# A change to a kernel

A Trainium2 kernel in Tile. Each change is traced through the code before it is run; then its result is given, and at the end why.

## The inputs

From the reference program:

~~~python
D_MODEL = 2048
BATCH = 1
SEQ = 256
DEPTH = 1
HEAD_DIM = 128
ATTN_GROUPS = ((128, 1), (512, 4), (2048, 16))
HEADS_PER_GROUP = 4
N_ATTN_HEADS = HEADS_PER_GROUP * len(ATTN_GROUPS)
ATTN_WIDTH = N_ATTN_HEADS * HEAD_DIM
ATTN_OUT_WIDTH = HEADS_PER_GROUP * HEAD_DIM
ROPE_THETA = 10000.0
POOL_WINDOWS = (2, 4, 8, 16)
POOL_GROUP_DIM = D_MODEL // 8
POOL_WIDTH = len(POOL_WINDOWS) * POOL_GROUP_DIM
N_MEM = 256
MEM_HEADS = 4
MEM_HEAD_DIM = D_MODEL // 8
MEM_WIDTH = MEM_HEADS * MEM_HEAD_DIM
N_BRANCHES = 3
IN_COLS = POOL_WIDTH + 3 * ATTN_WIDTH + MEM_WIDTH + N_BRANCHES * D_MODEL
D_FF = 5632
EPS = 1e-6
NEG = -1e30
kernel_name = "hybrid_gated_pool_dilated_mem_encoder"
_drawn_inputs = setup_inputs
def setup_inputs(seed: int = 0) -> dict:
    key = jax.random.key(seed)
    ks = iter(jax.random.split(key, 32))
    L = DEPTH
    def w(shape, fan_in):
        return jax.random.normal(next(ks), shape, jnp.float32) * fan_in ** -0.5
    def gain(shape):
        return 1.0 + 0.02 * jax.random.normal(next(ks), shape, jnp.float32)
    return {
        "x": jax.random.normal(next(ks), (BATCH, SEQ, D_MODEL), jnp.float32),
        "mem": jax.random.normal(next(ks), (BATCH, N_MEM, D_MODEL), jnp.float32),
        "positions": jnp.broadcast_to(jnp.arange(SEQ, dtype=jnp.int32), (BATCH, SEQ)),
        "ffn1_norm": gain((L, D_MODEL)),
        "ffn1_w_gate": w((L, D_MODEL, D_FF), D_MODEL),
        "ffn1_w_up": w((L, D_MODEL, D_FF), D_MODEL),
        "ffn1_w_down": w((L, D_FF, D_MODEL), D_FF),
        "mix_norm": gain((L, D_MODEL)),
        "w_in": w((L, D_MODEL, IN_COLS), D_MODEL),
        "b_gate": 0.01 * jax.random.normal(next(ks), (L, N_BRANCHES * D_MODEL), jnp.float32),
        "pool_w": w((L, len(POOL_WINDOWS), POOL_GROUP_DIM, POOL_GROUP_DIM), POOL_GROUP_DIM),
        "pool_scale": gain((L, POOL_WIDTH)),
        "mem_norm": gain((L, D_MODEL)),
        "w_mem_kv": w((L, D_MODEL, 2 * MEM_WIDTH), D_MODEL),
        "w_up_pool": w((L, POOL_WIDTH, D_MODEL), POOL_WIDTH),
        "w_up_attn": w((L, ATTN_OUT_WIDTH, D_MODEL), ATTN_OUT_WIDTH),
        "w_up_mem": w((L, MEM_WIDTH, D_MODEL), MEM_WIDTH),
        "w_out": w((L, D_MODEL, D_MODEL), D_MODEL),
        "ffn2_norm": gain((L, D_MODEL)),
        "ffn2_w_gate": w((L, D_MODEL, D_FF), D_MODEL),
        "ffn2_w_up": w((L, D_MODEL, D_FF), D_MODEL),
        "ffn2_w_down": w((L, D_FF, D_MODEL), D_FF),
        "final_norm": gain((D_MODEL,)),
    }
def setup_inputs(seed=0):
    import zlib
    import numpy as np
    out = dict(_drawn_inputs(seed))
    spreads = {}
    factors = {'ffn1_norm': 6.409,
     'mix_norm': 5.801,
     'b_gate': 35.837,
     'pool_scale': 20.088,
     'mem_norm': 35.058,
     'ffn2_norm': 25.261,
     'final_norm': 21.102}
    for name, (base, spread) in spreads.items():
        noise = np.random.default_rng([zlib.crc32(name.encode()), seed]).standard_normal(out[name].shape)
        drawn = base * np.exp(spread * noise) if base else spread * noise
        out[name] = __import__('jax').numpy.asarray(drawn.astype(out[name].dtype))
    for name, factor in factors.items():
        out[name] = (out[name] * factor).astype(out[name].dtype)
    return out
~~~

## The kernel

This version passes the check below. Parts that the changes do not touch are left out, as marked.

~~~python
from contextlib import ExitStack
import numpy as np
import concourse.bass as bass
import concourse.tile as tile
from concourse import mybir
from concourse._compat import with_exitstack
F32 = mybir.dt.float32
F32R = mybir.dt.float32r
BF16 = mybir.dt.bfloat16
I32 = mybir.dt.int32
AF = mybir.ActivationFunctionType
ALU = mybir.AluOpType
AX = mybir.AxisListType
P = 128
S = 256
T = S // P
D = 2048
KB = D // P
DFF = 5632
CW = 512
NCH = D // CW
EPS = 1e-6
NEG = -1e30
HEADS = 4
GROUPS = ((128, 1), (512, 4), (2048, 16))
WINDOWS = (2, 4, 8, 16)
POOLW = 1024
ATTNW = 1536
MEMW = 1024
C_Q = POOLW
C_K = C_Q + ATTNW
C_V = C_K + ATTNW
C_M = C_V + ATTNW
C_G = C_M + MEMW
ROUND = 1.5 * 2.0 ** 23
ROUND_FAR = 1.5 * 2.0 ** 33
WARM = 9
SPREAD = 32
SEVEN = (0, 2, 4, 6)
QUARTERS = {3: (0,), 4: (1,), 5: (2,), 6: (3,)}
STEPS = (0, 1, *sum((((c, c + 1), c + 2) for c in range(9)), ()), (9, 11))
def turn_parts():
    from fractions import Fraction
    pi = Fraction(
        314159265358979323846264338327950288419716939937510582097494459230781640628620899,
        10 ** 80,
    )
    rest = 1 / (2 * pi)
    parts = []
    for bits in (14, 26, 38, 50, 62):
        n = int(rest * 2 ** bits)
        parts.append(float(n) / 2.0 ** bits)
        rest -= Fraction(n, 2 ** bits)
    return parts
@with_exitstack
def tile_encoder_layer(ctx: ExitStack, tc: tile.TileContext, a: dict, out: bass.AP):
    nc = tc.nc
    sb = ctx.enter_context(tc.tile_pool(name="sb", bufs=1))
    ps = ctx.enter_context(tc.tile_pool(name="ps", bufs=1, space=bass.MemoryType.PSUM))
    count = [0]
    def nm(s):
        count[0] += 1
        return f"{s}{count[0]}"
    def slot(shape, dtype=F32, name="slot"):
        return sb.tile(shape, dtype, tag="slot", bufs=14, name=nm(name))
    def lslot():
        return slot([P, 2, 4, S], F32R, "lhs")
    def tmp(shape, name="tmp", dtype=F32):
        return sb.tile(shape, dtype, tag="tmp", bufs=4, name=nm(name))
    def half_tmp(shape, dtype, name):
        return sb.tile(shape, dtype, tag="half", bufs=2, name=nm(name))
    def small(shape, name="sm"):
        return sb.tile(shape, F32, tag="small", bufs=10, name=nm(name))
    def psum(i, shape, name="bank"):
        return ps.tile(shape, F32, tag=f"p{i}", bufs=1, name=nm(name))
    turn = {"acc": 0, "bank": 0}
    def acc_banks(sets=((0, 1), (2, 3))):
        turn["acc"] += 1
        return [psum(i, [P, CW], "acc") for i in sets[turn["acc"] % len(sets)]]
    def bank(shape, among=(4, 5, 6, 7)):
        turn["bank"] += 1
        return psum(among[turn["bank"] % len(among)], shape)
    def split(hi, lo, src, scale=None):
        if scale is None:
            nc.scalar.activation(hi, src, AF.Copy)
            nc.vector.tensor_sub(lo, src, hi.bitcast(F32))
        else:
            nc.scalar.activation(hi, src, AF.Copy, scale=scale)
            nc.vector.scalar_tensor_tensor(lo, src, scale, hi.bitcast(F32), op0=ALU.mult, op1=ALU.subtract)
    def operands():
        return [sb.tile([P, 2, CW], F32R, tag=tag, bufs=4, name=nm(tag)) for tag in ("wh", "wl")]
    def kept(wf, n):
        halves = [operands() for _ in range(2)]
        for i, (wh, wl) in enumerate(halves):
            m = min(2, n - 2 * i)
            split(wh[:, :m], wl[:, :m], wf[:, 2 * i : 2 * i + m])
        return halves
    def weights(w, row, col):
        wf = sb.tile([P, 4, CW], F32, tag="wf", bufs=3, name=nm("wf"))
        nc.sync.dma_start(out=wf, in_=w[col // CW, row // CW].rearrange("p (k c) -> p k c", k=4))
        return kept(wf, 4)
    def pair_weights(w, cols, j, seven, piece=2, beside=()):
        wf = sb.tile([P, 4, CW], F32, tag="wf", bufs=3, name=nm("wf"))
        beside = list(beside)
        halves = [operands() for _ in range(2)] if piece < 2 else None
        for n in range(2):
            block = w[n][cols[n] // CW, j // 2].rearrange("p (k c) -> p k c", k=4)
            for k in range(0, 2, piece):
                if beside:
                    beside.pop(0)()
                r = slice(2 * n + k, 2 * n + k + piece)
                nc.sync.dma_start(out=wf[:, r], in_=block[:, 2 * (j % 2) + k : 2 * (j % 2) + k + piece])
                if piece < 2:
                    wh, wl = halves[n]
                    split(wh[:, k : k + 1], wl[:, k : k + 1], wf[:, r])
        if not seven:
            return halves or kept(wf, 4)
        sums = slot([P, 4, CW], F32, "sums")
        nc.vector.tensor_add(sums[:, 0:2], wf[:, 1:3], wf[:, 3:4].to_broadcast([P, 2, CW]))
        nc.vector.tensor_add(sums[:, 2], sums[:, 0], wf[:, 2])
        nc.vector.tensor_add(sums[:, 3], sums[:, 2], wf[:, 0])
        th, tl = slot([P, 4, CW], F32R, "sumsh"), slot([P, 4, CW], F32R, "sumsl")
        for r in (slice(0, 2), slice(2, 4)):
            nc.scalar.activation(th[:, r], sums[:, r], AF.Copy)
            nc.vector.tensor_sub(tl[:, r], sums[:, r], th[:, r].bitcast(F32))
        return *kept(wf, 3), (th, tl)
    later = []
    pending = set()
    def queue(*work, soon=False):
        later.extend((f, soon) for f in work)
    def pop(ticks):
        due = max([k + 1 for k, (_, soon) in enumerate(later) if soon], default=0)
        n = max(-(-due // ticks), -(-len(later) // SPREAD))
        for _ in range(min(n, len(later))):
            later.pop(0)[0]()
    def flush():
        while later:
            later.pop(0)[0]()
    def gemm(lhs, w, row, col, last=False, sets=((0, 1), (2, 3))):
        parts = acc_banks(sets)
        n = 4 * len(lhs)
        order = []
        for kb in range(0, n, 4):
            order += [[(kb + k, t) for t in range(T)] for k in range(4)]
        if last:
            tail = sum(order[-6:], [])
            order = order[:-6] + [[x for x in tail if x[1] == t] for t in range(T)]
        W = {}
        for pairs in order:
            for kb, t in pairs:
                if kb // 4 not in W:
                    W[kb // 4] = weights(w, row + kb * P, col)
                L = lhs[kb // 4]
                if t == 0 and kb % 4 == 0 and id(L) in pending:
                    flush()
                if t == 0 and kb:
                    pop(n - kb)
                wh, wl = W[kb // 4][kb // 2 % 2]
                k = kb % 4
                hi = L[:, 0, k, t * P : (t + 1) * P]
                lo = L[:, 1, k, t * P : (t + 1) * P]
                nc.tensor.matmul(parts[t], lo, wh[:, k % 2], start=kb == 0, stop=False)
                nc.tensor.matmul(parts[t], hi, wh[:, k % 2], start=False, stop=False)
                nc.tensor.matmul(parts[t], hi, wl[:, k % 2], start=False, stop=kb == n - 1)
        return parts
    SEVEN_PRODUCTS = {
        "q1": (2, 1), "q7": (5, 5), "q5": (4, 4), "q6": (6, 6), "q2": (0, 0), "q4": (1, 7), "q3": (7, 2),
    }
    EIGHT_PRODUCTS = {"q2": (0, 0), "q4": (1, 0), "q3": (0, 1), "q8": (1, 1)}
    BANK = {"q1": 0, "q6": 1, "q7": 2, "q5": 3, "q2": 4, "q4": 5, "q3": 6, "q8": 7}
    def pair_gemm(lhs, w, cols, order, sevens, out, after_seven=(), before=None, pieces=None):
        pop(1)
        Q = {}
        def product(q, lhsh, lhsl, wh, wl, first, final):
            if q not in Q:
                Q[q] = psum(BANK[q], [P, CW], q)
            nc.tensor.matmul(Q[q], lhsl, wh, start=first, stop=False)
            nc.tensor.matmul(Q[q], lhsh, wh, start=False, stop=False)
            nc.tensor.matmul(Q[q], lhsh, wl, start=False, stop=final)
        def block(W, b):
            wh, wl = W[min(b // 2, 2)]
            i = b - 4 if b >= 4 else b % 2
            return wh[:, i], wl[:, i]
        def left_block(j, k, t):
            has, L = lhs[j]
            if has:
                return L[:, 0, 2 * k + t], L[:, 1, 2 * k + t]
            tile, half = L
            tok = slice(t * P, (t + 1) * P)
            return tile[:, 0, 2 * half + k, tok], tile[:, 1, 2 * half + k, tok]
        def steps(j, W):
            if j in sevens:
                L = lhs[j][1]
                for q, (i, b) in SEVEN_PRODUCTS.items():
                    yield q, (L[:, 0, i], L[:, 1, i]), block(W, b)
            else:
                for q, (t, n) in EIGHT_PRODUCTS.items():
                    for k in range(2):
                        yield q, left_block(j, k, t), block(W, 2 * n + k)
        total = {q: 0 for q in BANK}
        for j in order:
            if j in sevens:
                for q in SEVEN_PRODUCTS:
                    total[q] += 1
            else:
                for q in EIGHT_PRODUCTS:
                    total[q] += 2
        uses = {q: 0 for q in BANK}
        left = sum(7 if j in sevens else 8 for j in order)
        for j in order:
            if id(lhs[j]) in pending:
                flush()
            beside = before(j) if before is not None else ()
            W = pair_weights(w, cols, j, j in sevens, pieces(j) if pieces else 2, beside or ())
            for q, left_ops, right_ops in steps(j, W):
                uses[q] += 1
                product(q, *left_ops, *right_ops, uses[q] == 1, uses[q] == total[q])
                left -= 1
                if uses[q] == total[q]:
                    finish(q, Q, out)
                if left:
                    pop(left)
            if j == sevens[-1]:
                queue(*after_seven, soon=True)
    def finish(q, Q, out):
        (c11, c21), (c12, c22) = [[out[n][:, t] for t in range(T)] for n in range(2)]
        if q == "q1":
            nc.scalar.activation(c11, Q["q1"], AF.Copy)
        elif q == "q6":
            Q["v"] = half_tmp([P, CW], F32, "v")
            nc.vector.tensor_sub(Q["v"], Q["q6"], c11)
            nc.vector.tensor_sub(c21, Q["q7"], Q["v"])
            nc.vector.tensor_add(c12, Q["q5"], Q["v"])
            nc.vector.tensor_sub(c22, Q["q5"], c21)
        elif q not in ("q7", "q5"):
            c = {"q2": c11, "q4": c21, "q3": c12, "q8": c22}[q]
            nc.vector.tensor_add(c, Q[q], c)
    one = sb.tile([P, 1], F32, name="one")
    nc.vector.memset(one, 1.0)
    nc.scalar.activation(one, one, AF.Copy)
    idle_in = slot([P, CW], BF16, "idle")
    nc.vector.memset(idle_in, 0.0)
    idle_out = psum(7, [P, CW], "idle")
    for _ in range(WARM):
        nc.tensor.matmul(idle_out, idle_in[:, :P], idle_in, start=True, stop=True)
    gains = sb.tile([P, 4 * KB + 8], F32, name="gains")
    nc.sync.dma_start(out=gains, in_=a["gains"])
    g_ffn1, g_mix, g_mem, g_ffn2 = (gains[:, i * KB : (i + 1) * KB] for i in range(4))
    pool_scale = gains[:, 4 * KB :]
    ident = sb.tile([P, P], F32, name="ident")
    nc.gpsimd.memset(ident, 1.0)
    nc.gpsimd.affine_select(
        out=ident, in_=ident, pattern=[[-1, P]], base=0, channel_multiplier=1, compare_op=ALU.is_equal, fill=0.0
    )
    X = sb.tile([P, T, D], F32, name="X")
    def pair_tiles():
        kept, tiles = [], []
        for j in range(KB // 2):
            if j in SEVEN:
                tiles.append((True, slot([P, 2, 8, P], F32R, "seven")))
            else:
                if len(kept) % 2 == 0:
                    shared = lslot()
                kept.append(j)
                tiles.append((False, (shared, (len(kept) - 1) % 2)))
        return tiles
    def fill_pair(place, src, gain, early=False):
        seven, L = place
        if not seven:
            tile, half = L
            def part(k):
                j = 2 * half + k
                split(tile[:, 0, j], tile[:, 1, j], src()[:, k], gain[:, k : k + 1])
            return [lambda k=k: part(k) for k in range(2)]
        F = tmp([P, 8, P], "blocks")
        def own(k):
            nc.scalar.activation(
                F[:, 2 * k : 2 * k + 2], src()[:, k].rearrange("p (t c) -> p t c", t=T), AF.Copy, scale=gain[:, k : k + 1]
            )
        def sums():
            nc.vector.tensor_sub(F[:, 4], F[:, 3], F[:, 1])
            nc.vector.tensor_sub(F[:, 5], F[:, 2], F[:, 3])
            nc.vector.tensor_sub(F[:, 6], F[:, 2], F[:, 4])
            nc.vector.tensor_sub(F[:, 7], F[:, 0], F[:, 6])
        def parts(r):
            split(L[:, 0, r], L[:, 1, r], F[:, r])
        if early:
            def one(k):
                own(k)
                parts(slice(2 * k, 2 * k + 2))
            return [lambda: one(0), lambda: one(1), sums, lambda: parts(slice(4, 8))]
        return [lambda: own(0), lambda: own(1), sums, lambda: parts(slice(0, 8))]
    def turn_steps(src, half, among, then):
        state = {}
        def one(k, t):
            if not state:
                state["b"] = bank([P, 2, S], among)
            c = (2 * half + k) * P
            nc.tensor.transpose(state["b"][:, k, t * P : (t + 1) * P], src[:, t, c : c + P], ident)
        return [lambda k=k, t=t: one(k, t) for k in range(2) for t in range(T)] + then(lambda: state["b"])
    def turned_lhs(src, among, gain=None):
        L = lslot()
        pending.add(id(L))
        def then(half):
            def part(b, k=slice(0, 2)):
                r = slice(2 * half + k.start, 2 * half + k.stop)
                split(L[:, 0, r], L[:, 1, r], b()[:, k], None if gain is None else gain[:, r])
                if half and k.stop == 2:
                    pending.discard(id(L))
            if gain is None:
                return lambda b: [lambda: part(b)]
            return lambda b: [lambda k=k: part(b, slice(k, k + 1)) for k in range(2)]
        return L, [f for half in range(2) for f in turn_steps(src, half, among, then(half))]
    def turned_pairs(places, n, src, among, gain):
        pieces = []
        for half in range(2):
            place = places[2 * n + half]
            pending.add(id(place))
            g = gain[:, 2 * half : 2 * half + 2]
            pieces += turn_steps(src, half, among, lambda b, place=place, g=g: fill_pair(place, b, g))
            pieces.append(lambda place=place: pending.discard(id(place)))
        return pieces
    def turn_pieces(dst, src):
        to = dst.rearrange("p k (t i c) -> p t k i c", t=T, c=32)
        frm = src.rearrange("p t (k j c) -> p t k j c", j=4, c=32)
        def piece(i):
            for j in range(4):
                nc.vector.transpose(to[32 * j : 32 * j + 32, :, :, i], frm[32 * i : 32 * i + 32, :, :, j])
        return [lambda i=i: piece(i) for i in range(4)]
    def transposed(src, gain=None):
        L = lslot()
        pending.add(id(L))
        y = tmp([P, 4, S], "turned")
        def split_piece(half):
            r = slice(2 * half, 2 * half + 2)
            if gain is None:
                split(L[:, 0, r], L[:, 1, r], y[:, r])
            else:
                for j in range(2 * half, 2 * half + 2):
                    split(L[:, 0, j], L[:, 1, j], y[:, j], gain[:, j : j + 1])
            if half:
                pending.discard(id(L))
        queue(*turn_pieces(y, src))
        queue(*(lambda half=half: split_piece(half) for half in range(2)))
        return L
    def sumsq(ssq, t, n, src):
        junk = half_tmp([P, CW], BF16, "junk")
        nc.scalar.activation(junk, src, AF.Square, accum_out=ssq[:, t, n : n + 1])
    def rstd_tile(nt=T):
        return sb.tile([P, nt], F32, tag="rstd", bufs=4, name=nm("rstd"))
    def rstd_of(ssq, nt=T, r=None):
        if r is None:
            r = rstd_tile(nt)
        v, q = small([P, nt]), small([P, nt])
        nc.vector.reduce_sum(v, ssq, axis=AX.X)
        nc.vector.tensor_scalar(v, v, 1.0 / D, EPS, op0=ALU.mult, op1=ALU.add)
        nc.scalar.activation(q, v, AF.Sqrt)
        nc.vector.reciprocal(r, q)
        nc.vector.tensor_mul(q, r, r)
        nc.vector.tensor_mul(q, q, v)
        nc.vector.tensor_scalar(q, q, -0.5, 1.5, op0=ALU.mult, op1=ALU.add)
        nc.vector.tensor_mul(r, r, q)
        return r
    def late_rstd(ssq):
        r = rstd_tile()
        queue(lambda: rstd_of(ssq, r=r))
        return r
    def ssq_tile():
        return sb.tile([P, T, NCH], F32, tag="ssq", bufs=2, name=nm("ssq"))
    lhs1 = pair_tiles()
    ssq1 = ssq_tile()
    rstd1 = []
    xts = []
    def load_x(j):
        if j % 4 == 0:
            xts.append(slot([P, 8, S], F32, "xt"))
        xt = xts[-1][:, 2 * (j % 4) : 2 * (j % 4) + 2]
        step = 1 if j == 0 else 2
        fill = fill_pair(lhs1[j], lambda: xt, g_ffn1[:, 2 * j : 2 * j + 2], early=j == 0)
        def part(k):
            nc.sync.dma_start(out=xt[:, k : k + step], in_=a["xT"][:, 2 * j + k : 2 * j + k + step, :])
            for f in fill[:1] if step == 1 else fill:
                f()
            del fill[:1]
            if step == 1 and k == 1:
                queue(*fill)
        def rows(q):
            t, half = q // 2, slice((q % 2) * D // 2, (q % 2 + 1) * D // 2)
            nc.sync.dma_start(out=X[:, t, half], in_=a["x"][t * P : (t + 1) * P, half])
            def squares():
                for n in (2 * (q % 2), 2 * (q % 2) + 1):
                    sumsq(ssq1, t, n, X[:, t, n * CW : (n + 1) * CW])
            queue(squares)
        pieces = [lambda k=k: part(k) for k in range(0, 2, step)]
        return pieces + [lambda q=q: rows(q) for q in QUARTERS.get(j, ())]
    def ffn(lhs, rstd, w_gate, w_up, w_down, after_chunk, operand=None, first=None, side={}):
        hT = {}
        turns = []
        def up(c, after_down, before_down):
            nonlocal turns
            opening = c == 0 and first is not None
            kw = dict(before=first, pieces=lambda j: 1 if j == 0 else 2) if opening else {}
            g, u = tmp([P, T, CW], "gate"), tmp([P, T, CW], "up")
            sevens = SEVEN[-1:] if c == 0 else SEVEN[2::2] if c == 1 else SEVEN
            order = (1, 0, 3, 2, 5, 4, 6, 7) if after_down else range(KB // 2)
            pair_gemm(lhs, (w_gate, w_up), (c * CW, c * CW), order, sevens, (g, u), turns, **kw)
            if opening:
                queue(lambda: rstd.append(rstd_of(ssq1)), soon=True)
            def silu(t):
                nc.scalar.activation(g[:, t], g[:, t], AF.Silu, scale=rstd[0][:, t : t + 1])
            def product(t):
                nc.vector.scalar_tensor_tensor(
                    u[:, t], u[:, t], rstd[0][:, t : t + 1], g[:, t], op0=ALU.mult, op1=ALU.mult
                )
            queue(*(lambda t=t, f=f: f(t) for t in range(T) for f in (silu, product)), soon=True)
            hT[c], turns = turned_lhs(u, (4, 5) if before_down else (0, 1))
            if before_down:
                queue(*turns)
                turns = []
        def down(chunks, pieces, final):
            operands = [hT.pop(c) for c in range(*chunks)]
            for n in range(NCH):
                if pieces:
                    queue(*pieces[n], soon=True)
                acc = gemm(operands, w_down, chunks[0] * CW, n * CW, last=final and n == NCH - 1 and first is None)
                def residual(t, n=n, acc=acc):
                    xs = X[:, t, n * CW : (n + 1) * CW]
                    nc.vector.scalar_tensor_tensor(xs, acc[t], 0.5, xs, op0=ALU.mult, op1=ALU.add)
                    if final:
                        after_chunk(n, t)
                queue(*(lambda t=t, f=residual: f(t) for t in range(T)), soon=True)
                if final and operand is not None:
                    operand(n)
        for i, step in enumerate(STEPS):
            if isinstance(step, int):
                up(step, i > 0 and not isinstance(STEPS[i - 1], int), not isinstance(STEPS[i + 1], int))
            else:
                down(step, side.get(i, ()), i == len(STEPS) - 1)
    rope = sb.tile([P, T, 2, P], F32, name="rope")
    H = 64
    def rope_pieces():
        freq = tmp([P, H], "freq")
        pos_i = sb.tile([P, T], I32, name="pos_i")
        pos = small([P, T], "pos")
        work = slot([P, 14, T * H], F32, "angle")
        hi_r = slot([P, T * H], F32R, "hi_r")
        whole = slot([P, 10, T * H], F32, "whole")
        ang, hi, lo, acc = work[:, 10], work[:, 11], work[:, 12], work[:, 13]
        prod = work[:, :10]
        def load():
            nc.sync.dma_start(out=freq, in_=a["freq"])
            nc.sync.dma_start(out=pos_i, in_=a["positions"])
        def angles():
            nc.vector.tensor_copy(pos, pos_i)
            for t in range(T):
                nc.vector.tensor_scalar(ang[:, t * H : (t + 1) * H], freq, pos[:, t : t + 1], None, op0=ALU.mult)
            nc.vector.tensor_copy(hi_r, ang)
            nc.vector.tensor_copy(hi, hi_r.bitcast(F32))
            nc.vector.tensor_sub(lo, ang, hi)
            for i, part in enumerate(turn_parts()):
                nc.vector.tensor_scalar(work[:, i], lo, part, None, op0=ALU.mult)
                nc.vector.tensor_scalar(work[:, 5 + i], hi, part, None, op0=ALU.mult)
        def within(m):
            nc.vector.tensor_scalar(whole, prod, m, -m, op0=ALU.add, op1=ALU.add)
            nc.vector.tensor_sub(prod, prod, whole)
        def wrap(x):
            nc.vector.tensor_scalar(whole[:, 0], x, ROUND, -ROUND, op0=ALU.add, op1=ALU.add)
            nc.vector.tensor_sub(x, x, whole[:, 0])
        def total():
            nc.vector.tensor_add(acc, work[:, 4], work[:, 9])
            wrap(acc)
            for i in (3, 8, 2, 7, 1, 6, 0, 5):
                nc.vector.tensor_add(acc, acc, work[:, i])
                wrap(acc)
        def tables():
            quarter = ang
            nc.vector.tensor_scalar_add(quarter, acc, 0.25)
            wrap(quarter)
            scale = float(np.float32(2 * np.pi))
            for t in range(T):
                c, s = quarter[:, t * H : (t + 1) * H], acc[:, t * H : (t + 1) * H]
                nc.scalar.activation(rope[:, t, 0, :H], c, AF.Sin, scale=scale)
                nc.scalar.activation(rope[:, t, 0, H:], c, AF.Sin, scale=scale)
                nc.scalar.activation(rope[:, t, 1, :H], s, AF.Sin, scale=-scale)
                nc.scalar.activation(rope[:, t, 1, H:], s, AF.Sin, scale=scale)
        return [load, angles, lambda: within(ROUND_FAR), lambda: within(ROUND), total, tables]
    mem_lhs_in = []
    mem_rstd = []
    def mem_pieces():
        ssq = ssq_tile()
        rows, columns = {}, {}
        def load(t=None, n=None):
            if t is not None:
                rows[t] = slot([P, D], F32, "mem")
                nc.sync.dma_start(out=rows[t], in_=a["mem"][t * P : (t + 1) * P, :])
            else:
                columns[n] = tmp([P, 4, S], "xt")
                nc.sync.dma_start(out=columns[n], in_=a["memT"][:, 4 * n : 4 * n + 4, :])
        def squares(t, n):
            sumsq(ssq, t, n, rows[t][:, n * CW : (n + 1) * CW])
            if (t, n) == (T - 1, NCH - 1):
                mem_rstd.append(rstd_of(ssq))
        def operand(n, k):
            if k == 0:
                mem_lhs_in.append(lslot())
            L, j = mem_lhs_in[n], 4 * n + k
            split(L[:, 0, k], L[:, 1, k], columns[n][:, k], g_mem[:, j : j + 1])
        def operands(n):
            return [lambda k=k: operand(n, k) for k in range(4)]
        def all_squares(t):
            return [lambda n=n: squares(t, n) for n in range(NCH)]
        return [
            [lambda: load(n=0), lambda: load(t=0)],
            [lambda: load(n=1), lambda: load(t=1), *operands(0), *all_squares(0)],
            [lambda: load(n=2), lambda: load(n=3), *operands(1), *all_squares(1)],
            [*operands(2), *operands(3)],
        ]
    def side_work():
        return {len(STEPS) - 1: mem_pieces()}
    lhs_mix = []
    ssq2 = ssq_tile()
    def after1(n, t):
        src = X[:, :, n * CW : (n + 1) * CW]
        sumsq(ssq2, t, n, src[:, t])
    def operand1(n):
        src = X[:, :, n * CW : (n + 1) * CW]
        L, pieces = turned_lhs(src, (4, 5, 6, 7), g_mix[:, 4 * n : 4 * n + 4])
        lhs_mix.append(L)
        queue(*[lambda: None] * 2, *pieces, soon=True)
    ffn(
        lhs1, rstd1, a["ffn1_w_gate"], a["ffn1_w_up"], a["ffn1_w_down"], after1,
        operand1, first=load_x, side=side_work(),
    )
    rstd2 = late_rstd(ssq2)
    def scaled_copy(dst, acc, r):
        def copy(t):
            nc.scalar.activation(dst[:, t], acc[t], AF.Copy, scale=r[:, t : t + 1])
        queue(*(lambda t=t: copy(t) for t in range(T)), soon=True)
    def scaled_split(dst, acc, r):
        def part(t):
            split(dst[:, 0, t], dst[:, 1, t], acc[t], r[:, t : t + 1])
        queue(*(lambda t=t: part(t) for t in range(T)), soon=True)
    w_in = a["w_in"]
    mem_lhs = [lslot() for _ in range(2)]
    THREE = ((1, 0), (0, 0), (0, 1))
    def mem_head(qT, kT, v, h, L):
        state = {}
        def scores():
            b = bank([P, T, S])
            for t in range(T):
                for db in range(2):
                    j = 2 * h + db
                    for x, y in THREE:
                        nc.tensor.matmul(
                            b[:, t], qT[:, x, j, t * P : (t + 1) * P], kT[:, y, j],
                            start=db == 0 and x == 1, stop=db == 1 and y == 1,
                        )
            mx, den = small([P, T]), small([P, T])
            scale = 256 ** -0.5
            nc.vector.reduce_max(mx, b, axis=AX.X)
            nc.vector.tensor_scalar(mx, mx, -scale, None, op0=ALU.mult)
            p = half_tmp([P, T, S], F32, "pm")
            for t in range(T):
                nc.scalar.activation(
                    p[:, t], b[:, t], AF.Exp, bias=mx[:, t : t + 1], scale=scale, accum_out=den[:, t : t + 1]
                )
            nc.vector.reciprocal(den, den)
# ... lines 568 to 570 left out
        def turn(mb, t):
            if mb == t == 0:
                state["y"] = bank([P, 2, S])
            nc.tensor.transpose(
                state["y"][:, mb, t * P : (t + 1) * P], state["p"][:, t, mb * P : (mb + 1) * P], ident
            )
        def parts():
            pT = state["pT"] = tmp([P, 2, 2, S], "pTs", F32R)
            split(pT[:, 0], pT[:, 1], state["y"])
        def values(db):
            if db == 0:
                state["b"] = bank([P, 2, S])
            c = h * 2 * P + db * P
            for mb in range(2):
                for x, z in THREE:
                    nc.tensor.matmul(
                        state["b"][:, db], v[:, x, mb, c : c + P], state["pT"][:, z, mb],
                        start=mb == 0 and x == 1, stop=mb == 1 and z == 1,
                    )
        def result(L):
            j = 2 * h
            split(L[:, 0, j : j + 2], L[:, 1, j : j + 2], state["b"])
        turns = [lambda mb=mb, t=t: turn(mb, t) for t in range(T) for mb in range(2)]
        return [scores], [*turns, parts], [lambda: values(0), lambda: values(1), lambda L=L: result(L)]
    for n in range(2):
        acc = gemm(mem_lhs_in, a["w_mem_kv"], 0, n * CW)
# ... lines 597 to 599 left out
        acc = gemm(mem_lhs_in, a["w_mem_kv"], 0, MEMW + n * CW)
        v = slot([P, 2, T, CW], F32R, "vm")
        scaled_split(v, acc, mem_rstd[0])
        acc = gemm(lhs_mix, w_in, 0, C_M + n * CW)
# ... lines 604 to 610 left out
        queue(lambda n=n: pending.discard(id(mem_lhs[n])))
# ... lines 612 to 614 left out
    def convert_band(g):
        nc.scalar.activation(band[:, g : g + 2], band_f[:, g : g + 2], AF.Copy)
    queue(*(lambda g=g: convert_band(g) for g in (0, 2)))
    pool_lhs = [lslot(), lslot()]
    def pooling(n, u):
# ... lines 620 to 642 left out
        L = pool_lhs[n]
# ... lines 644 to 660 left out
        acc = gemm(lhs_mix, w_in, 0, n * CW)
        u = slot([P, 2, T, CW], F32R, "u")
        scaled_split(u, acc, rstd2)
        queue(lambda n=n, u=u: pooling(n, u))
        queue(lambda n=n: pending.discard(id(pool_lhs[n])))
    merged = [slot([P, T, 2 * CW], F32, "merged") for _ in range(2)]
    def merged_chunk(n):
        return merged[n // 2][:, :, (n % 2) * CW : (n % 2 + 1) * CW]
    def gated(i, n, lhs, w_up, first, beside=None):
        bg = half_tmp([P, CW], F32, "bg")
        nc.sync.dma_start(
            out=bg, in_=a["b_gate"][:, i * D + n * CW : i * D + (n + 1) * CW].partition_broadcast(P)
        )
        acc = gemm(lhs_mix, w_in, 0, C_G + i * D + n * CW)
        g = tmp([P, T, CW], "gate")
        def gate(t, acc=acc):
            nc.vector.scalar_tensor_tensor(
                g[:, t], acc[t], rstd2[:, t : t + 1], bg, op0=ALU.mult, op1=ALU.add
            )
            nc.scalar.activation(g[:, t], g[:, t], AF.Sigmoid)
# ... lines 681 to 685 left out
        def merge(t):
            if first:
                nc.vector.tensor_mul(m[:, t], y[t], g[:, t])
            else:
                nc.vector.tensor_mul(g[:, t], y[t], g[:, t])
                nc.vector.tensor_add(m[:, t], m[:, t], g[:, t])
# ... lines 692 to 697 left out
    def scale_rope():
        for t in range(T):
            nc.vector.tensor_scalar(rope[:, t], rope[:, t], rstd2[:, t : t + 1], None, op0=ALU.mult)
# ... lines 701 to 727 left out
        acc = gemm(lhs_mix, w_in, 0, C_V + g * CW)
# ... lines 729 to 743 left out
        scale = 128 ** -0.5
# ... lines 745 to 754 left out
    def turned_scores(state):
        def one(k, t):
            if k == t == 0:
                state["pT"] = tmp([P, 4, S], "pT")
            if k % 2 == t == 0:
                state["b"] = bank([P, 2, S])
            nc.tensor.transpose(
                state["b"][:, k % 2, t * P : (t + 1) * P], state["p"][:, t, k * P : (k + 1) * P], ident
            )
        def copy(k):
            nc.scalar.activation(state["pT"][:, k : k + 2], state["b"], AF.Copy)
        return [
            f for k in (0, 2)
            for f in [lambda i=i, t=t: one(i, t) for i in (k, k + 1) for t in range(T)] + [lambda k=k: copy(k)]
        ]
    def mix_values(h, pT):
        b = bank([P, S])
        cols = slice(h * P, (h + 1) * P)
        for mb in range(T):
            nc.tensor.matmul(b, values[0][:, mb, cols], pT[:, mb], start=mb == 0, stop=False)
        for g in (1, 2):
            for t in range(T):
                blk = slice(t * P, (t + 1) * P)
                nc.tensor.matmul(
                    b[:, blk], values[g][:, t, cols], pT[:, 1 + g, blk], start=False, stop=g == 2 and t == T - 1
                )
        split(attn_lhs[0][:, 0, h], attn_lhs[0][:, 1, h], b)
    for n in range(NCH):
        state = {}
        queue(lambda h=n, state=state: scores(h, state))
        queue(*[lambda: None] * 5, *turned_scores(state))
        gated(2, n, mem_lhs, a["w_up_mem"], False, lambda h=n, state=state: mix_values(h, state["pT"]))
    pending.add(id(attn_lhs[0]))
    queue(lambda: pending.discard(id(attn_lhs[0])))
    merged_lhs = []
    for n in range(NCH):
        gated(1, n, attn_lhs, a["w_up_attn"], False)
        merged_lhs.append(transposed(merged_chunk(n)))
    lhs3 = pair_tiles()
    ssq3 = ssq_tile()
    for n in range(NCH):
        acc = gemm(merged_lhs, a["w_out"], 0, n * CW)
        xs = X[:, :, n * CW : (n + 1) * CW]
        def residual(t, n=n, acc=acc, xs=xs):
            nc.vector.tensor_add(xs[:, t], acc[t], xs[:, t])
            sumsq(ssq3, t, n, xs[:, t])
        queue(*(lambda t=t, f=residual: f(t) for t in range(T)), soon=True)
        queue(*turned_pairs(lhs3, n, xs, (4, 5, 6, 7) if n < NCH - 1 else (0, 1), g_ffn2[:, 4 * n : 4 * n + 4]), soon=n < NCH - 1)
    rstd3 = late_rstd(ssq3)
    ssq4 = ssq_tile()
    gains4 = []
    XG = []
    def after2(n, t):
        c = slice(n * CW, (n + 1) * CW)
        if n == 0 and t == 0:
            gains4.append(slot([P, D], F32, "gf"))
            XG.extend(slot([P, D], F32, "xg") for _ in range(T))
            nc.sync.dma_start(out=gains4[0], in_=a["final_norm"].partition_broadcast(P))
        gf = gains4[0]
        sumsq(ssq4, t, n, X[:, t, c])
        nc.vector.tensor_mul(XG[t][:, c], X[:, t, c], gf[:, c])
        if n == 2 and t == T - 1:
            nc.scalar.activation(one, ssq4[:, 0, :1], AF.Sqrt)
        if n == NCH - 1:
            r = rstd_of(ssq4[:, t : t + 1], 1)
            rows = slice(t * P, (t + 1) * P)
            for c0, c1, c2 in ((0, 640, 1024), (1024, 1664, 2048)):
                nc.vector.tensor_scalar(XG[t][:, c0:c1], XG[t][:, c0:c1], r, None, op0=ALU.mult)
                nc.scalar.activation(XG[t][:, c1:c2], XG[t][:, c1:c2], AF.Copy, scale=r)
                (nc.scalar if c0 else nc.sync).dma_start(out=out[rows, c0:c2], in_=XG[t][:, c0:c2])
    ffn(lhs3, [rstd3], a["ffn2_w_gate"], a["ffn2_w_up"], a["ffn2_w_down"], after2)
    flush()
_MATRICES = [
# ... lines 828 to 830 left out
def _token_order():
    r = np.arange(16).reshape(4, 4).T.reshape(-1)
    return (r[:, None] + 16 * np.arange(S // 16)).reshape(-1)
def _constants():
# ... lines 835 to 841 left out
    for w in WINDOWS:
        lo, hi = np.clip(i - w // 2, 0, S), np.clip(i + w // 2 + 1, 0, S)
        inside = (i[:, None] >= lo) & (i[:, None] < hi)
        bands.append(inside - (hi - lo) * np.eye(S))
        counts.append(hi - lo)
    band = np.stack(bands).astype(np.float32).reshape(4, T, P, S).transpose(2, 0, 1, 3)
    inv = np.float32(1) / np.stack(counts).astype(np.float32)
# ... lines 849 to 855 left out
def kernel(**inputs):
# ... lines 857 to 859 left out
    order = _token_order()
    x = i["x"][0][order]
    def columns(v):
        return v.reshape(-1, P).T
    def blocks(v):
        return v.reshape(S, KB, P).transpose(2, 1, 0)
    def tiles(w):
        k, n = w.shape
        w = w.reshape(k // CW, 4, P, n // CW, CW).transpose(3, 0, 2, 1, 4)
        return w.reshape(n // CW, k // CW, P, 4 * CW)
# ... lines 870 to 887 left out
    args = {
        k[3:]: nc.dram_tensor(k, v.shape, mybir.dt.from_np(v.dtype), kind="ExternalInput").ap()
        for k, v in arrays.items()
    }
    out = nc.dram_tensor("out", (S, D), F32, kind="ExternalOutput").ap()
# ... lines 893 to 899 left out
~~~

## The check

Each version is built for the chip and then run in the instruction-level simulator with its race detector on. The run must end, and the outputs must be finite and agree with the reference within bounds. A version can fail by a data race, a semaphore race, a deadlock, NaN or inf, wrong values, a read of memory that it has not written, or a refusal by the build. The simulator fills memory that was never written with NaN and refuses most reads of bytes that still belong to an earlier tile. Tile gives a tile its slot at its first write; tiles of one tag take their slots in the order in which the code first writes them, while other ready work may be reordered; a deadlock over slots is found when the kernel is built. The race detector takes semaphore waits and drains, with what follows from them, as order. Queue order serves between TensorE's matmuls and transposes, except in the row-tile case below; on another engine it does not order a compute instruction's write after an earlier compute instruction's read, whatever the distance. It also counts as data races, when nothing orders them, two engines on one PSUM bank and 32-partition quadrant, reads included; two matmuls from different row tiles of one tiling mode into one bank and quadrant; and two Pool instructions in which different Q7 cores both read or both write the same 16 partitions, the cores being counted from each operand's start partition. A wait on an engine's compute instruction covers its earlier compute instructions. Most reads of SBUF or PSUM bytes last written under another tensor's name are refused, padding included.

## Change 1, to the kernel above

~~~diff
--- before.py
+++ after.py
@@ -36,9 +36,10 @@
 ROUND_FAR = 1.5 * 2.0 ** 33
 WARM = 9
 SPREAD = 32
-SEVEN = (0, 2, 4, 6)
+SEVEN = (1, 2, 3, 5, 6)
 QUARTERS = {3: (0,), 4: (1,), 5: (2,), 6: (3,)}
-STEPS = (0, 1, *sum((((c, c + 1), c + 2) for c in range(9)), ()), (9, 11))
+HID = DFF // CW
+BETWEEN = 4
 def turn_parts():
     from fractions import Fraction
     pi = Fraction(
@@ -57,6 +58,7 @@
     nc = tc.nc
     sb = ctx.enter_context(tc.tile_pool(name="sb", bufs=1))
     ps = ctx.enter_context(tc.tile_pool(name="ps", bufs=1, space=bass.MemoryType.PSUM))
+    dr = ctx.enter_context(tc.tile_pool(name="dr", bufs=1, space=bass.MemoryType.DRAM))
     count = [0]
     def nm(s):
         count[0] += 1
@@ -88,7 +90,7 @@
             nc.scalar.activation(hi, src, AF.Copy, scale=scale)
             nc.vector.scalar_tensor_tensor(lo, src, scale, hi.bitcast(F32), op0=ALU.mult, op1=ALU.subtract)
     def operands():
-        return [sb.tile([P, 2, CW], F32R, tag=tag, bufs=4, name=nm(tag)) for tag in ("wh", "wl")]
+        return [sb.tile([P, 2, CW], F32R, tag=tag, bufs=6, name=nm(tag)) for tag in ("wh", "wl")]
     def kept(wf, n):
         halves = [operands() for _ in range(2)]
         for i, (wh, wl) in enumerate(halves):
@@ -168,7 +170,7 @@
     }
     EIGHT_PRODUCTS = {"q2": (0, 0), "q4": (1, 0), "q3": (0, 1), "q8": (1, 1)}
     BANK = {"q1": 0, "q6": 1, "q7": 2, "q5": 3, "q2": 4, "q4": 5, "q3": 6, "q8": 7}
-    def pair_gemm(lhs, w, cols, order, sevens, out, after_seven=(), before=None, pieces=None):
+    def pair_gemm(lhs, w, cols, order, sevens, out, after_seven=(), before=None, pieces=None, between=()):
         pop(1)
         Q = {}
         def product(q, lhsh, lhsl, wh, wl, first, final):
@@ -207,6 +209,9 @@
                     total[q] += 2
         uses = {q: 0 for q in BANK}
         left = sum(7 if j in sevens else 8 for j in order)
+        done = 0
+        between = list(between)
+        places = [BETWEEN + (7 * len(sevens) - 1 - BETWEEN) * i // max(1, len(between) - 1) for i in range(len(between))]
         for j in order:
             if id(lhs[j]) in pending:
                 flush()
@@ -218,11 +223,17 @@
                 left -= 1
                 if uses[q] == total[q]:
                     finish(q, Q, out)
+                done += 1
+                while places and done >= places[0]:
+                    places.pop(0)
+                    between.pop(0)()
                 if left:
                     pop(left)
             if j == sevens[-1]:
                 queue(*after_seven, soon=True)
     def finish(q, Q, out):
+        if not out:
+            out.extend(tmp([P, T, CW], name) for name in ("gate", "up"))
         (c11, c21), (c12, c22) = [[out[n][:, t] for t in range(T)] for n in range(2)]
         if q == "q1":
             nc.scalar.activation(c11, Q["q1"], AF.Copy)
@@ -252,7 +263,7 @@
     nc.gpsimd.affine_select(
         out=ident, in_=ident, pattern=[[-1, P]], base=0, channel_multiplier=1, compare_op=ALU.is_equal, fill=0.0
     )
-    X = sb.tile([P, T, D], F32, name="X")
+    XD = [[dr.tile([P, CW], F32, name=f"x{n}{t}") for t in range(T)] for n in range(NCH)]
     def pair_tiles():
         kept, tiles = [], []
         for j in range(KB // 2):
@@ -371,6 +382,7 @@
     ssq1 = ssq_tile()
     rstd1 = []
     xts = []
+    rows_of = []
     def load_x(j):
         if j % 4 == 0:
             xts.append(slot([P, 8, S], F32, "xt"))
@@ -386,24 +398,36 @@
                 queue(*fill)
         def rows(q):
             t, half = q // 2, slice((q % 2) * D // 2, (q % 2 + 1) * D // 2)
-            nc.sync.dma_start(out=X[:, t, half], in_=a["x"][t * P : (t + 1) * P, half])
+            if q % 2 == 0:
+                rows_of.append(slot([P, D], F32, "x"))
+            X = rows_of[t]
+            nc.sync.dma_start(out=X[:, half], in_=a["x"][t * P : (t + 1) * P, half])
             def squares():
                 for n in (2 * (q % 2), 2 * (q % 2) + 1):
-                    sumsq(ssq1, t, n, X[:, t, n * CW : (n + 1) * CW])
+                    sumsq(ssq1, t, n, X[:, n * CW : (n + 1) * CW])
+                    nc.gpsimd.dma_start(out=XD[n][t], in_=X[:, n * CW : (n + 1) * CW])
             queue(squares)
         pieces = [lambda k=k: part(k) for k in range(0, 2, step)]
         return pieces + [lambda q=q: rows(q) for q in QUARTERS.get(j, ())]
-    def ffn(lhs, rstd, w_gate, w_up, w_down, after_chunk, operand=None, first=None, side={}):
+    def x_chunk(n):
+        xs = tmp([P, T, CW], "xs")
+        for t in range(T):
+            nc.sync.dma_start(out=xs[:, t], in_=XD[n][t])
+        return xs
+    def ffn(lhs, rstd, w_gate, w_up, w_down, after_chunk, operand=None, first=None, side=()):
         hT = {}
         turns = []
-        def up(c, after_down, before_down):
+        def up(c):
             nonlocal turns
             opening = c == 0 and first is not None
             kw = dict(before=first, pieces=lambda j: 1 if j == 0 else 2) if opening else {}
-            g, u = tmp([P, T, CW], "gate"), tmp([P, T, CW], "up")
-            sevens = SEVEN[-1:] if c == 0 else SEVEN[2::2] if c == 1 else SEVEN
-            order = (1, 0, 3, 2, 5, 4, 6, 7) if after_down else range(KB // 2)
-            pair_gemm(lhs, (w_gate, w_up), (c * CW, c * CW), order, sevens, (g, u), turns, **kw)
+            out = []
+            sevens = SEVEN[-1:] if c == 0 else SEVEN[2:] if c == 1 else SEVEN
+            order = [j for j in range(KB // 2) if j not in sevens]
+            order = range(KB // 2) if c == 0 else [*sevens, *order]
+            between = down_pieces(c - 2) if c > 1 else ()
+            pair_gemm(lhs, (w_gate, w_up), (c * CW, c * CW), order, sevens, out, turns, between=between, **kw)
+            g, u = out
             if opening:
                 queue(lambda: rstd.append(rstd_of(ssq1)), soon=True)
             def silu(t):
@@ -413,29 +437,41 @@
                     u[:, t], u[:, t], rstd[0][:, t : t + 1], g[:, t], op0=ALU.mult, op1=ALU.mult
                 )
             queue(*(lambda t=t, f=f: f(t) for t in range(T) for f in (silu, product)), soon=True)
-            hT[c], turns = turned_lhs(u, (4, 5) if before_down else (0, 1))
-            if before_down:
+            hT[c], turns = turned_lhs(u, (0, 1) if c < HID - 1 else (4, 5))
+            if c == HID - 1:
                 queue(*turns)
-                turns = []
-        def down(chunks, pieces, final):
-            operands = [hT.pop(c) for c in range(*chunks)]
-            for n in range(NCH):
-                if pieces:
-                    queue(*pieces[n], soon=True)
-                acc = gemm(operands, w_down, chunks[0] * CW, n * CW, last=final and n == NCH - 1 and first is None)
-                def residual(t, n=n, acc=acc):
-                    xs = X[:, t, n * CW : (n + 1) * CW]
-                    nc.vector.scalar_tensor_tensor(xs, acc[t], 0.5, xs, op0=ALU.mult, op1=ALU.add)
-                    if final:
-                        after_chunk(n, t)
-                queue(*(lambda t=t, f=residual: f(t) for t in range(T)), soon=True)
-                if final and operand is not None:
-                    operand(n)
-        for i, step in enumerate(STEPS):
-            if isinstance(step, int):
-                up(step, i > 0 and not isinstance(STEPS[i - 1], int), not isinstance(STEPS[i + 1], int))
-            else:
-                down(step, side.get(i, ()), i == len(STEPS) - 1)
+        def down_pieces(c):
+            L = hT.pop(c)
+            W = {}
+            def piece(n, t):
+                if t == 0:
+                    W[n] = weights(w_down, c * CW, n * CW)
+                b = psum(7, [P, CW], "down")
+                for k in range(4):
+                    wh, wl = W[n][k // 2]
+                    hi = L[:, 0, k, t * P : (t + 1) * P]
+                    lo = L[:, 1, k, t * P : (t + 1) * P]
+                    nc.tensor.matmul(b, lo, wh[:, k % 2], start=k == 0, stop=False)
+                    nc.tensor.matmul(b, hi, wh[:, k % 2], start=False, stop=False)
+                    nc.tensor.matmul(b, hi, wl[:, k % 2], start=False, stop=k == 3)
+                y = half_tmp([P, CW], F32, "y")
+                nc.scalar.activation(y, b, AF.Copy, scale=0.5)
+                nc.gpsimd.dma_start(out=XD[n][t], in_=y, accum_op=ALU.add)
+            return [lambda n=n, t=t: piece(n, t) for n in range(NCH) for t in range(T)]
+        for c in range(HID):
+            up(c)
+        operands = [hT.pop(c) for c in (HID - 2, HID - 1)]
+        for n in range(NCH):
+            if side:
+                queue(*side[n], soon=True)
+            xs = x_chunk(n)
+            acc = gemm(operands, w_down, (HID - 2) * CW, n * CW, last=n == NCH - 1 and first is None)
+            def residual(t, n=n, acc=acc, xs=xs):
+                nc.vector.scalar_tensor_tensor(xs[:, t], acc[t], 0.5, xs[:, t], op0=ALU.mult, op1=ALU.add)
+                after_chunk(n, t, xs)
+            queue(*(lambda t=t, f=residual: f(t) for t in range(T)), soon=True)
+            if operand is not None:
+                operand(n, xs)
     rope = sb.tile([P, T, 2, P], F32, name="rope")
     H = 64
     def rope_pieces():
@@ -515,21 +551,18 @@
             [lambda: load(n=2), lambda: load(n=3), *operands(1), *all_squares(1)],
             [*operands(2), *operands(3)],
         ]
-    def side_work():
-        return {len(STEPS) - 1: mem_pieces()}
     lhs_mix = []
     ssq2 = ssq_tile()
-    def after1(n, t):
-        src = X[:, :, n * CW : (n + 1) * CW]
-        sumsq(ssq2, t, n, src[:, t])
-    def operand1(n):
-        src = X[:, :, n * CW : (n + 1) * CW]
+    def after1(n, t, xs):
+        nc.gpsimd.dma_start(out=XD[n][t], in_=xs[:, t])
+        sumsq(ssq2, t, n, xs[:, t])
+    def operand1(n, src):
         L, pieces = turned_lhs(src, (4, 5, 6, 7), g_mix[:, 4 * n : 4 * n + 4])
         lhs_mix.append(L)
         queue(*[lambda: None] * 2, *pieces, soon=True)
     ffn(
         lhs1, rstd1, a["ffn1_w_gate"], a["ffn1_w_up"], a["ffn1_w_down"], after1,
-        operand1, first=load_x, side=side_work(),
+        operand1, first=load_x, side=mem_pieces(),
     )
     rstd2 = late_rstd(ssq2)
     def scaled_copy(dst, acc, r):
@@ -793,10 +826,11 @@
     lhs3 = pair_tiles()
     ssq3 = ssq_tile()
     for n in range(NCH):
+        xs = x_chunk(n)
         acc = gemm(merged_lhs, a["w_out"], 0, n * CW)
-        xs = X[:, :, n * CW : (n + 1) * CW]
         def residual(t, n=n, acc=acc, xs=xs):
             nc.vector.tensor_add(xs[:, t], acc[t], xs[:, t])
+            nc.gpsimd.dma_start(out=XD[n][t], in_=xs[:, t])
             sumsq(ssq3, t, n, xs[:, t])
         queue(*(lambda t=t, f=residual: f(t) for t in range(T)), soon=True)
         queue(*turned_pairs(lhs3, n, xs, (4, 5, 6, 7) if n < NCH - 1 else (0, 1), g_ffn2[:, 4 * n : 4 * n + 4]), soon=n < NCH - 1)
@@ -804,15 +838,15 @@
     ssq4 = ssq_tile()
     gains4 = []
     XG = []
-    def after2(n, t):
+    def after2(n, t, xs):
         c = slice(n * CW, (n + 1) * CW)
         if n == 0 and t == 0:
             gains4.append(slot([P, D], F32, "gf"))
             XG.extend(slot([P, D], F32, "xg") for _ in range(T))
             nc.sync.dma_start(out=gains4[0], in_=a["final_norm"].partition_broadcast(P))
         gf = gains4[0]
-        sumsq(ssq4, t, n, X[:, t, c])
-        nc.vector.tensor_mul(XG[t][:, c], X[:, t, c], gf[:, c])
+        sumsq(ssq4, t, n, xs[:, t])
+        nc.vector.tensor_mul(XG[t][:, c], xs[:, t], gf[:, c])
         if n == 2 and t == T - 1:
             nc.scalar.activation(one, ssq4[:, 0, :1], AF.Sqrt)
         if n == NCH - 1:
~~~

### Trace

1. Hunks in order.
- Constants: SEVEN has five pairs; HID = 11 and BETWEEN = 4 replace STEPS.
- A DRAM pool `dr` appears; `wh`/`wl` go from 4 to 6 buffers.
- `pair_gemm` takes `between`; `finish` creates gate and up tiles (tag tmp) at its first call.
- X leaves SBUF; XD is eight DRAM tiles [128, 512].
- `load_x` stages rows in two "slot" tiles and stores to XD from gpsimd.
- `x_chunk` loads a chunk into tag tmp.
- `ffn` replaces the old down steps by `down_pieces` (bank 7, tag half, accumulating DMA) and one final two-chunk gemm.
- `after1`, `operand1`, `after2` and the `w_out` loop take `xs`.

2. Space. X gave up 2*2048*4 = 16384 bytes per partition. Each `wh`/`wl` tile is 2*512*4 = 4096 bytes; two more of each of two tags adds 16384. The net is zero. Staged rows (8 KiB) and `y` (2 KiB) fit their existing tags.

3. Pair layout. Non-seven pairs are 0, 4, 7: 0 and 4 share one `lslot`, and 7 takes half 0 of a second one, whose half 1 is neither written nor read. For j = 0, now non-seven, `fill_pair` returns two lambdas; `part(0)` runs one, `part(1)` the other, and `queue(*fill)` gets an empty list. For c = 1 pairs 1 and 2 are stored as sevens but multiplied as eights; `left_block` reads `L[:, 0, 2 * k + t]`, the four blocks that `own` wrote in order 2k+t. The data agrees.

4. Does `finish` meet complete banks? With c = 5 the order is 1,2,3,5,6,0,4,7. At j = 6 the products come q1, q7, q5, q6, so q6 finds q7 and q5 complete, and c11 holds only q1. q2, q4, q3 and q8 complete in j = 7. For c = 0 sevens = (6,) and j = 7 is still last. q1 always finishes first, so `out` has two tiles before `g, u = out`.

5. Bank 7. `places` for five sevens is 4 + 30*i//7: 4, 8, 12, 16, 21, 25, 29, 34. All eight pieces run before product 35; q8 first appears in the eights after that. The earlier chunk's q8 was read by its last `tensor_add`, earlier in the code. Each `psum(7, ...)` is a separate tile with one buffer, so the next piece's first matmul waits for the Copy that reads `b`. The start flag at k = 0 opens each group and nothing else is open in that bank. Could turning in banks 0 and 1 meet q1 and q6? `after_seven` is queued once q6 has finished, and `pop(left)` at left = 1 empties all soon work before the next chunk.

6. hT chain. `up(2)` pops hT[0], turned during `up(1)`; `up(10)` pops hT[8]; the last gemm takes 9 and 10. Chunks 0 to 8 go by accumulation and 9 and 10 by `residual`, eleven in all, each scaled 0.5. hT[10] is pending, so `gemm` flushes at kb = 4 before reading it.

7. Operand buffers. Inside a seven pair two `wh` and two `wl` are live for j, and two each for W[n], which may survive into the next j (n's two t pieces). The next j adds two: 6 exactly, all with earlier releases. `wf` tiles die at their splits and sums.

8. Tag tmp, four slots, is the likeliest deadlock. When g10 is first written, g9 is done by `pop(1)` and u9 awaits turning: u9, g10, u10. Final gemms: xs0 is loaded with g10 and u10 live; col0 follows their turns in the queue. At xs1: xs0, col0, xs1, then col1 after xs0's turns. At xs2: xs0 and col0 are gone in gemm 1, leaving xs1, col1, xs2; queue order puts xs1's turning ahead of side[2], so col2 and col3 make col1, xs2, col2, col3 = 4. At xs3: xs2, col2, col3, xs3 = 4. Every release precedes the write that needs it. In the `w_out` loop two xs and the short-lived "blocks" tiles fit; the residual and turns of n are popped in gemm n+1, being soon. For n = 3 the queue has emptied by j = 6, before g0 is written.

9. Tag slot, 14. First chunk at j = 6: at most lhs1 7, xt 1, rows 2, sums 3 = 13. Later: 7 + two hT + 3 = 12. End of ffn1: hT 2, memory rows 2, lhs_mix 4, mem_lhs_in 4 = 12 once lhs1 is done. `w_out`: merged_lhs 4 + lhs3 7 = 11, plus merged 2 early on, with lhs_mix finished. No count exceeds 14.

10. XD: who writes first? `squares` stores all four n for both t, and the queue drains by `pop(1)` at the start of `up(1)`; the first accumulate comes in `up(2)`. In ffn2 the `w_out` residual has stored every chunk before `up(2)`. Are successive accumulates to one XD[n][t] ordered? The Trainium skill's DMA page warns that neither ring nor queue orders them and an add can be lost; a completion wait is needed. XD tiles come from a Tile pool, whose tracker sees each write after write and each read by `x_chunk`, and inserts waits on the DMA semaphores. The issuer is gpsimd, which that page requires for an accumulate, and both sides are fp32.

11. `y` and `xs` lifetimes. `y` is released only after its DMA, so bufs = 2 delays but does not overwrite; `v` shares that tag and is read at once in `finish`. `xs` is written by DMA, updated in place by VectorE, then read by the store, the squares and the transposes (in ffn2 by the squares and `tensor_mul`); nothing changes it afterwards. The last chunk's order split with `last=` writes both accumulators in full as before.

12. Queue cycles. sync may wait in `x_chunk` for accumulates on gpsimd; those need only earlier weights. gpsimd otherwise runs just the two setup ops for `ident`. No wait points forward.

13. Arithmetic. One more pair by seven products adds a little rounding; partial sums stay fp32 in DRAM. The gap to the bounds cannot be read from the code, but the method was already used for four pairs.

14. Weighing: no fault was followed to failure. The riskiest new access is `nc.gpsimd.dma_start(out=XD[n][t], in_=y, accum_op=ALU.add)`, closed by XD being allocated through `dr.tile`, so the tracker orders it. Some doubt remains over DRAM tile naming and the rounding margin. The forecast is a pass.

Verdict before the run: it passes the check (chance of passing: 80 in 100).

### Result

The version passed the check.

## Why change 1 passed

A near version read memory that it had not written, or went out of bounds:

~~~text
RuntimeError: Attempt to read data for sbuf tensor up14_103 (id: 22) accessed memory that's potentially conflicting with
  - blocks25_156 (line 71, id: 29)
~~~

From that version to this one:

~~~diff
--- before.py
+++ after.py
@@ -37,5 +37,5 @@
 WARM = 9
 SPREAD = 32
-SEVEN = (1, 3, 4, 6, 7)
+SEVEN = (1, 2, 3, 5, 6)
 QUARTERS = {3: (0,), 4: (1,), 5: (2,), 6: (3,)}
 HID = DFF // CW
@@ -233,4 +233,6 @@
                 queue(*after_seven, soon=True)
     def finish(q, Q, out):
+        if not out:
+            out.extend(tmp([P, T, CW], name) for name in ("gate", "up"))
         (c11, c21), (c12, c22) = [[out[n][:, t] for t in range(T)] for n in range(2)]
         if q == "q1":
@@ -420,10 +422,11 @@
             opening = c == 0 and first is not None
             kw = dict(before=first, pieces=lambda j: 1 if j == 0 else 2) if opening else {}
-            g, u = tmp([P, T, CW], "gate"), tmp([P, T, CW], "up")
+            out = []
             sevens = SEVEN[-1:] if c == 0 else SEVEN[2:] if c == 1 else SEVEN
             order = [j for j in range(KB // 2) if j not in sevens]
-            order = order + list(sevens) if c == 0 else list(sevens) + order
+            order = range(KB // 2) if c == 0 else [*sevens, *order]
             between = down_pieces(c - 2) if c > 1 else ()
-            pair_gemm(lhs, (w_gate, w_up), (c * CW, c * CW), order, sevens, (g, u), turns, between=between, **kw)
+            pair_gemm(lhs, (w_gate, w_up), (c * CW, c * CW), order, sevens, out, turns, between=between, **kw)
+            g, u = out
             if opening:
                 queue(lambda: rstd.append(rstd_of(ssq1)), soon=True)
~~~

The place most easily broken is `nc.vector.tensor_add(c, Q[q], c)` for q8. It reads `c22`, the t = 1 half of the up tile, which only `nc.vector.tensor_sub(c22, Q["q5"], c21)` in the q6 branch writes first. No seven product feeds q8, so it finishes with the last eight pair; q6 finishes with the last seven pair. An eight pair must therefore come after the sevens.

Here chunk 0 has `sevens = SEVEN[-1:]`, that is (6,), and `order = range(KB // 2)`. q1, q7, q5 and q6 finish in j = 6; q8, with a total of 14, finishes in j = 7. Later chunks use `[*sevens, *order]`.

In the near version `SEVEN` ended in 7 and chunk 0 took `order + list(sevens)`: 0 to 6 as eights, then 7. q8 reached 14 in j = 6, so its add read `c22` before anything wrote it. The message fits: a read of `up14_103` met bytes of `blocks25_156`, a tile of the same tag `tmp`. It names the tile; that the reader is the q8 add is deduced from the code. The old order with the new `SEVEN` would put 6 last and fail likewise (not run).

The rule is in the code's `finish`; the message shows the refused read.

On a chip. No chip run of this version is shown, and a pass in the simulator leaves that open.

The trace in hindsight. The forecast was right. Step 4 decided it: "For c = 0 sevens = (6,) and j = 7 is still last", so q6 has written `c22` before q8 adds to it. Step 12 is false where it says "gpsimd otherwise runs just the two setup ops": gpsimd also issues the plain XD stores in `squares`, in `after1` and in the `w_out` residual. Step 8 left out the opening chunk, where five "blocks" tiles share tag tmp with the gate and up tiles. The pass settles, for the simulator, step 13's rounding margin on these inputs and step 14's doubt over DRAM tile naming.

To carry over. When a change alters which pairs use seven products or their order, find for each chunk where each product finishes, and check that q6 writes `c22` before q8 adds to it.
